# A change to a kernel

A Trainium2 kernel in Tile for eight cores. Each change is traced through the code before it is run; then its result is given, and at the end why.

## The inputs

From the reference program:

~~~python
D_MODEL = 1024
BATCH = 1
SEQ = 512
DEPTH = 1
D_RNN = D_MODEL
RNN_BLOCKS = 16
RNN_BLOCK_W = D_RNN // RNN_BLOCKS
CONV_W = 4
LRU_C = 8.0
HEAD_DIM = 64
N_Q_HEADS = D_MODEL // HEAD_DIM
N_KV_HEADS = 4
GQA_GROUP = N_Q_HEADS // N_KV_HEADS
WINDOW = 128
ATTN_BLOCK = WINDOW
ROPE_THETA = 10000.0
Q_W = N_Q_HEADS * HEAD_DIM
KV_W = N_KV_HEADS * HEAD_DIM
D_FF = 4 * D_MODEL
PLE_DIM = 256
NORM_EPS = 1e-6
IN_WIDTHS = [D_RNN, D_RNN, Q_W, KV_W, KV_W, D_MODEL, D_MODEL]
IN_TOTAL = int(sum(IN_WIDTHS))
SPLIT_IDX = [int(v) for v in np.cumsum(IN_WIDTHS)[:-1]]
kernel_name = 'hybrid_rglru_swa_sink_gated_block'
_drawn_inputs = setup_float32
def setup_float32(seed: int = 0) -> dict:
    key = jax.random.key(0)
    ks = jax.random.split(key, 24)
    f32 = jnp.float32
    L = DEPTH
    def nrm(k, shape, scale):
        return jax.random.normal(k, shape, f32) * scale
    u = jax.random.uniform(ks[10], (L, D_RNN), f32, minval=0.9, maxval=0.999)
    s_a = u ** (1.0 / LRU_C)
    lru_lambda = jnp.log(s_a) - jnp.log1p(-s_a)
    return {
        'x': nrm(ks[0], (BATCH, SEQ, D_MODEL), 1.0),
        'p': nrm(ks[1], (DEPTH, BATCH, SEQ, PLE_DIM), 1.0),
        'g_mix': 1.0 + nrm(ks[2], (L, D_MODEL), 0.02),
        'w_in': nrm(ks[3], (L, D_MODEL, IN_TOTAL), D_MODEL ** -0.5),
        'conv_w': nrm(ks[4], (L, CONV_W, D_RNN), CONV_W ** -0.5),
        'conv_b': nrm(ks[5], (L, D_RNN), 0.01),
        'w_rg': nrm(ks[6], (L, RNN_BLOCKS, RNN_BLOCK_W, RNN_BLOCK_W), RNN_BLOCK_W ** -0.5),
        'b_rg': nrm(ks[7], (L, D_RNN), 0.01),
        'w_ig': nrm(ks[8], (L, RNN_BLOCKS, RNN_BLOCK_W, RNN_BLOCK_W), RNN_BLOCK_W ** -0.5),
        'b_ig': nrm(ks[9], (L, D_RNN), 0.01),
        'lru_lambda': lru_lambda,
        'w_rnn_proj': nrm(ks[11], (L, D_RNN, D_MODEL), D_RNN ** -0.5),
        'q_gain': 1.0 + nrm(ks[12], (L, HEAD_DIM), 0.02),
        'k_gain': 1.0 + nrm(ks[13], (L, HEAD_DIM), 0.02),
        'sinks': nrm(ks[14], (L, N_Q_HEADS), 0.5),
        'w_attn_proj': nrm(ks[15], (L, Q_W, D_MODEL), Q_W ** -0.5),
        'w_out': nrm(ks[16], (L, D_MODEL, D_MODEL), D_MODEL ** -0.5),
        'g_mlp': 1.0 + nrm(ks[17], (L, D_MODEL), 0.02),
        'w_up': nrm(ks[18], (L, D_MODEL, D_FF), D_MODEL ** -0.5),
        'w_down': nrm(ks[19], (L, D_FF, D_MODEL), D_FF ** -0.5),
        'g_ple': 1.0 + nrm(ks[20], (L, D_MODEL), 0.02),
        'w_ple_gate': nrm(ks[21], (L, D_MODEL, D_MODEL), D_MODEL ** -0.5),
        'w_ple_proj': nrm(ks[22], (L, PLE_DIM, D_MODEL), PLE_DIM ** -0.5),
    }
def setup_float32(seed=0):
    import zlib
    import numpy as np
    out = dict(_drawn_inputs(seed))
    spreads = {}
    factors = {'g_mix': 7.687,
     'conv_b': 9.256,
     'b_rg': 57.987,
     'b_ig': 51.896,
     'q_gain': 8.0,
     'k_gain': 8.0,
     'sinks': 64.0,
     'g_mlp': 17.072,
     'g_ple': 200.0,
     'w_ple_gate': 29.144,
     'p': 8.0,
     'w_ple_proj': 8.0}
    for name, (base, spread) in spreads.items():
        noise = np.random.default_rng([zlib.crc32(name.encode()), seed]).standard_normal(out[name].shape)
        drawn = base * np.exp(spread * noise) if base else spread * noise
        out[name] = __import__('jax').numpy.asarray(drawn.astype(out[name].dtype))
    for name, factor in factors.items():
        out[name] = (out[name] * factor).astype(out[name].dtype)
    return out
def setup_inputs():
    return {k: jnp.asarray(v).astype(jnp.bfloat16) for k, v in setup_float32(0).items()}
~~~

## The kernel

This version passes the check below.

~~~python
import numpy as np
import concourse.bass as bass
import concourse.tile as tile
from concourse import mybir
from concourse.masks import make_identity
AF = mybir.ActivationFunctionType
ALU = mybir.AluOpType
AX = mybir.AxisListType
BF = mybir.dt.bfloat16
F32 = mybir.dt.float32
ALL = ("core_a", "core_b", "hbm")
GROUPS = [list(range(8))]
EPS = 1e-6
NEG = -1e30
def input_shard_spec():
    return {
        "x": (None, ALL, None),
        "conv_w": (None, None, ALL),
        "conv_b": (None, ALL),
        "w_rg": (None, ALL, None, None),
        "b_rg": (None, ALL),
        "w_ig": (None, ALL, None, None),
        "b_ig": (None, ALL),
        "lru_lambda": (None, ALL),
        "w_rnn_proj": (None, None, ALL),
        "sinks": (None, ALL),
        "w_attn_proj": (None, None, ALL),
        "w_out": (None, None, ALL),
        "g_mlp": (None, ALL),
        "w_up": (None, None, ALL),
        "w_down": (None, ALL, None),
        "g_ple": (None, ALL),
        "w_ple_gate": (None, None, ALL),
        "w_ple_proj": (None, None, ALL),
    }
def _tables():
    inv = 10000.0 ** (-np.arange(0, 64, 2, dtype=np.float32) / np.float32(64))
    ang = np.arange(512, dtype=np.float32)[:, None] * inv[None, :].astype(np.float32)
    c, s = np.cos(ang).astype(np.float32), np.sin(ang).astype(np.float32)
    both = np.stack([c.reshape(4, 128, 32), s.reshape(4, 128, 32)], 0)
    return np.ascontiguousarray(both.transpose(2, 0, 1, 3).reshape(128, 256))
def kernel(tc, ins, outs):
    nc = tc.nc
    out = outs[0]
    V, S, G, T = nc.vector, nc.scalar, nc.gpsimd, nc.tensor
    ET = mybir.EngineType
    table = nc.inline_tensor(_tables())
    with (
        tc.tile_pool(name="w", bufs=1) as wp,
        tc.tile_pool(name="ex", bufs=1) as xp,
        tc.tile_pool(name="sb", bufs=1) as sp,
        tc.tile_pool(name="tmp", bufs=2) as tp,
        tc.tile_pool(name="ps", bufs=1, space=bass.MemoryType.PSUM) as pp,
    ):
        ring = [0]
        def bank(name, b, shape=(128, 512), dt=F32):
            return pp.tile(list(shape), dt, name=name, tag=f"b{b}", bufs=1)
        def mm(name, shape=(128, 512), dt=F32):
            ring[0] += 1
            return bank(name, ring[0] % 6, shape, dt)
        def tps(name, shape=(128, 1024)):
            return pp.tile(list(shape), BF, name=name, tag="tp", bufs=2)
        def sb(name, shape, dt=F32):
            return sp.tile(list(shape), dt, name=name)
        xh = [xp.tile([128, 4, 8, 64], BF, name=f"xh{c}") for c in range(2)]
        xo = xp.tile([64, 8, 128], BF, name="xo")
        CH = ((0, 128), (128, 256), (256, 512))
        u_all, m_all, h_all = ([xp.tile([128, 8, hi - lo], BF, name=f"{n}_all{c}") for c, (lo, hi) in enumerate(CH)]
                               for n in "umh")
        o_all = [xp.tile([128, 8, 256], BF, name=f"o_all{c}") for c in range(2)]
        s1_all = [xp.tile([128, 8, 2], F32, name=f"s1_all{c}") for c in range(2)]
        d_all = [xp.tile([128, 8, 128], BF, name=f"d_all{t}") for t in range(4)]
        x2_all = [xp.tile([128, 8, 128], BF, name=f"x2_all{t}") for t in range(4)]
        s2_all = [xp.tile([128, 8, 1], F32, name=f"s2_all{t}") for t in range(4)]
        y_all = [xp.tile([128, 8, 128], BF, name=f"y_all{t}") for t in range(4)]
        shared = xh + [xo] + u_all + o_all + m_all + h_all + s1_all + d_all + x2_all + s2_all + y_all
        xs = sb("xs", (128, 512), BF)
        gmb = sb("gmb", (128, 512), BF)
        nc.sync.dma_start(out=xs[:], in_=ins["x"][0].rearrange("t (h c) -> h t c", h=2))
        nc.sync.dma_start(out=gmb[:], in_=ins["g_mix"][0].rearrange("(h c) -> h c", h=2).unsqueeze(1).broadcast_to([2, 64, 512]))
        pid = nc.scalar.partition_id()
        w_in = ins["w_in"][0]
        def cols(dst, start, n, eng):
            eng.dma_start(out=dst, in_=w_in[:, bass.ds(start, n)].rearrange("(k p) f -> p k f", p=128))
        wx, wg, wga, wgb = (wp.tile([128, 8, 128], BF, name=n) for n in ("wx", "wg", "wga", "wgb"))
        wqkv = wp.tile([128, 8, 256], BF, name="wqkv")
        cols(wx[:], pid * 128, 128, nc.scalar)
        cols(wqkv[:, :, 0:128], pid * 128 + 2048, 128, nc.scalar)
        wkv = w_in[:, 3072:3584].rearrange("(k p) (a f) -> p k a f", p=128, a=2)
        gain = sb("gain", (128, 2, 64), BF)
        nc.sync.dma_start(out=gain[:, 0, :], in_=ins["q_gain"][0:1, :].broadcast_to([128, 64]))
        nc.sync.dma_start(out=gain[:, 1, :], in_=ins["k_gain"][0:1, :].broadcast_to([128, 64]))
        tab = sb("tab", (128, 2, 4, 32))
        nc.sync.dma_start(out=tab[:].rearrange("p a t d -> p (a t d)"), in_=table[:, :])
        vec = sb("vec", (10, 128), BF)
        for i, n in enumerate(("g_mlp", "g_ple")):
            nc.sync.dma_start(out=vec[8 + i:9 + i, :], in_=ins[n][0:1, :])
        wgs = sb("wgs", (128, 2, 64), BF)
        sink_b = sb("sink_b", (128, 2), BF)
        xt = sb("xt", (64, 8, 128), BF)
        idb = sb("idb", (128, 128), BF)
        onec = sb("onec", (128, 1))
        pm = sb("pm", (128, 2, 64))
        mhalf = sb("mhalf", (128, 6))
        zero = sb("zero", (128, 128), BF)
        v_sb = sb("v_sb", (128, 4, 65), BF)
        V.memset(zero[:], 0.0)
        epsc = sb("epsc", (128, 1))
        V.memset(epsc[:], EPS)
        V.memset(mhalf[:], -0.5)
        V.memset(onec[:], 1.0)
        oneb = sb("oneb", (128, 1), BF)
        V.memset(oneb[:], 1.0)
        one8 = sb("one8", (128, 8))
        V.memset(one8[:], 1.0)
        V.memset(v_sb[:, :, 64:65], 1.0)
        with tc.collective(
            replica_groups=GROUPS, sems=len(shared), shared_outs=[a[:] for a in shared]
        ) as cc, tc.manual_schedule(engines={ET.PE, ET.Activation, ET.DVE, ET.Pool, ET.SP}):
            sem = dict(zip([a.name for a in shared], cc.sems))
            def exchange(dst, src, **pattern):
                inc = cc.remote_dma_broadcast_einops(dst[:], src, remote_sem=sem[dst.name], **pattern)
                cc.wait_inc(sem[dst.name], inc, acquire=[dst[:]])
            def gather(dst, src):
                exchange(dst, src, repeat="R p f -> S p R f")
            def a2a(dst, src):
                exchange(dst, src, rearrange="R p S f -> S p R f")
            make_identity(nc, idb[:])
            for i, n in enumerate(("conv_b", "b_rg", "b_ig", "lru_lambda")):
                G.dma_start(out=vec[i:i + 1, :], in_=ins[n][0:1, :])
            G.dma_start(out=vec[4:8, :], in_=ins["conv_w"][0])
            G.dma_start(out=wgs[:, 0, :], in_=ins["w_rg"][0].rearrange("b i j -> (b i) j"))
            G.dma_start(out=wgs[:, 1, :], in_=ins["w_ig"][0].rearrange("b i j -> (b i) j"))
            G.dma_start(out=sink_b[:], in_=ins["sinks"][0:1, :].broadcast_to([128, 2]))
            dum = sb("dum", (128, 1))
            S.activation(dum[:], onec[:], AF.Sqrt)
            wps = bank("warm", 5)
            def spin(n):
                w = wps
                for i in range(n):
                    T.matmul(w[:, 0:128], zero[:], zero[:], start=True, stop=True)
            ssx = sb("ssx", (128, 1))
            jx = tp.tile([128, 512], BF, name="jx", bufs=1)
            V.tensor_tensor_reduce(out=jx[:], in0=xs[:], in1=xs[:], scale=1.0, scalar=0.0,
                                   op0=ALU.mult, op1=ALU.add, accum_out=ssx[:])
            for h in range(2):
                hs = slice(64 * h, 64 * h + 64)
                V.tensor_copy(pm[hs, :, :], idb[hs, hs].unsqueeze(1).broadcast_to([64, 2, 64]))
            sxp = bank("sxp", 0, (128, 1))
            spin(12)
            T.matmul(sxp[:], pm[:].rearrange("p a b -> p (a b)"), ssx[:], start=True, stop=True)
            rx = sb("rx", (128, 1))
            S.activation(rx[:], sxp[:], AF.Sqrt, scale=1.0 / 1024, bias=epsc[:])
            V.reciprocal(rx[:], rx[:])
            spin(9)
            hx = sb("hx", (128, 512), BF)
            hxT = [sb(f"hxT{c}", (128, 4, 64), BF) for c in range(2)]
            for c in range(2):
                cs = slice(256 * c, 256 * c + 256)
                V.scalar_tensor_tensor(out=hx[:, cs], in0=xs[:, cs], scalar=rx[:], in1=gmb[:, cs],
                                       op0=ALU.mult, op1=ALU.mult)
            for c in range(2):
                hps = tps(f"hps{c}", (128, 256))
                for j in range(2):
                    T.transpose(hps[:, 128 * j:128 * j + 128], hx[:, 256 * c + 128 * j:256 * c + 128 * j + 128], idb[:])
                V.tensor_copy(hxT[c][:].rearrange("p a b -> p (a b)"), hps[:])
                exchange(xh[c], hxT[c][:], repeat="R p c t -> S p c R t")
            G.memset(wqkv[0:1, 0, 128:129], 0.0)
            pid2 = nc.sync.partition_id()
            for a in range(2):
                nc.sync.dma_start(out=wqkv[:, :, 128 + 64 * a:192 + 64 * a],
                                  in_=wkv[:, :, a, bass.ds((pid2 // 2) * 64, 64)])
            cols(wg[:], pid2 * 128 + 1024, 128, nc.sync)
            cols(wga[:], pid2 * 128 + 3584, 128, nc.sync)
            cols(wgb[:], pid2 * 128 + 4608, 128, nc.sync)
            nc.sync.dma_start(out=xt[:].rearrange("p s f -> p (s f)"), in_=ins["x"][0])
            p_sb = sb("p_sb", (128, 4, 256), BF)
            nc.sync.dma_start(out=p_sb[:], in_=ins["p"][0, 0].rearrange("(t p) f -> p t f", p=128))
            def load_w(name, key, n, k=8):
                w = wp.tile([128, k, n], BF, name=name)
                nc.sync.dma_start(out=w[:], in_=ins[key][0].rearrange("(k p) f -> p k f", p=128))
                return w
            wpp = load_w("wpp", "w_ple_proj", 128, 2)
            wrp = load_w("wrp", "w_rnn_proj", 128)
            wap = load_w("wap", "w_attn_proj", 128)
            wo = load_w("wo", "w_out", 128)
            wu = load_w("wu", "w_up", 512)
            wd = wp.tile([128, 4, 1024], BF, name="wd")
            wd_in = ins["w_down"][0].rearrange("(k p) f -> p k f", p=128)
            wpg = wp.tile([128, 8, 128], BF, name="wpg")
            spin(10)
            hT = {}
            for c in range(2):
                for j in range(2):
                    for h in range(2):
                        hT[4 * h + 2 * c + j] = xh[c][:, 2 * j + h].rearrange("p r t -> p (r t)")
            KO = [0, 4, 1, 5, 2, 6, 3, 7]
            vps = tps("vps", (128, 10))
            T.transpose(vps[:], vec[:], idb[0:10, 0:10])
            spin(10)
            cv = sb("cv", (128, 10))
            sp_ = sb("sp_", (128, 1))
            hb = sb("hb", (128, 2))
            c8 = sb("c8", (128, 1))
            gq = sb("gq", (128, 2, 64))
            V.tensor_scalar(out=gq[:, 0, :], in0=gain[:, 0, :], scalar1=0.125, scalar2=None, op0=ALU.mult)
            V.tensor_copy(gq[:, 1, :], gain[:, 1, :])
            gn = sb("gn", (128, 2, 32))
            V.tensor_scalar(out=gn[:], in0=gq[:, :, 32:64], scalar1=-1.0, scalar2=None, op0=ALU.mult)
            rc = sb("rc", (128, 4, 3, 64))
            rs = sb("rs", (128, 4, 3, 64))
            for h, g in ((0, 0), (1, 0), (2, 1)):
                bc = [128, 4, 32]
                V.tensor_mul(rc[:, :, h, 0:32], tab[:, 0], gq[:, g:g + 1, 0:32].broadcast_to(bc))
                V.tensor_mul(rc[:, :, h, 32:64], tab[:, 0], gq[:, g:g + 1, 32:64].broadcast_to(bc))
                V.tensor_mul(rs[:, :, h, 0:32], tab[:, 1], gn[:, g:g + 1, :].broadcast_to(bc))
                V.tensor_mul(rs[:, :, h, 32:64], tab[:, 1], gq[:, g:g + 1, 0:32].broadcast_to(bc))
                if h == 0:
                    V.tensor_copy(cv[:], vps[:])
                    V.tensor_scalar(out=hb[:], in0=cv[:, 1:3], scalar1=0.5, scalar2=None, op0=ALU.mult)
                    S.activation(sp_[:], cv[:, 3:4], AF.Softplus, scale=-1.0)
                    S.activation(dum[:], sp_[:], AF.Tanh)
            V.tensor_scalar(out=c8[:], in0=sp_[:], scalar1=-8.0, scalar2=None, op0=ALU.mult)
            sink = sb("sink", (128, 2, 2))
            nsink = sb("nsink", (128, 2, 2))
            V.tensor_copy(sink[:], sink_b[:].unsqueeze(1).broadcast_to([128, 2, 2]))
            V.tensor_scalar(out=nsink[:], in0=sink[:], scalar1=-1.0, scalar2=None, op0=ALU.mult)
            id2 = sb("id2", (64, 64), BF)
            V.tensor_scalar(out=id2[:], in0=idb[0:64, 0:64], scalar1=2.0, scalar2=None, op0=ALU.mult)
            gh = sb("gh", (128, 1))
            V.tensor_scalar(out=gh[:], in0=cv[:, 8:9], scalar1=0.5, scalar2=None, op0=ALU.mult)
            wrg, wig = sb("wrg", (128, 128), BF), sb("wig", (128, 128), BF)
            for w, i in ((wrg, 0), (wig, 1)):
                G.memset(w[:], 0.0)
                for b in range(2):
                    G.tensor_copy(w[64 * b:64 * b + 64, 64 * b:64 * b + 64], wgs[64 * b:64 * b + 64, i, :])
            mask = sb("mask", (128, 2, 128))
            G.memset(mask[:], 0.0)
            G.affine_select(out=mask[:, 0, :], in_=mask[:, 0, :], compare_op=ALU.is_ge, fill=NEG, base=-1,
                            pattern=[[1, 128]], channel_multiplier=-1)
            G.affine_select(out=mask[:, 1, :], in_=mask[:, 1, :], compare_op=ALU.is_ge, fill=NEG, base=0,
                            pattern=[[-1, 128]], channel_multiplier=1)
            def z_part(ps, w, ks):
                for k in ks:
                    T.matmul(ps[:], w[:, k, :], hT[k], start=(k == KO[0]), stop=(k == KO[-1]))
            qps_ = [bank(f"qkv{i}", 1 + i, (128, 2, 256)) for i in range(2)]
            def qkv_mm(p, i, ks):
                t = 2 * p + i
                for k in ks:
                    T.matmul(qps_[p][:, i, :], hT[k][:, t * 128:(t + 1) * 128], wqkv[:, k, :],
                             start=(i == 0 and k == KO[0]), stop=(i == 1 and k == KO[-1]))
            zx = bank("zx", 0)
            z_part(zx, wx, KO[:4])
            z_part(zx, wx, KO[4:])
            for lo in (0, 128):
                for t in range(2):
                    for k in KO:
                        T.matmul(qps_[0][:, t, lo:lo + 128], hT[k][:, t * 128:(t + 1) * 128], wqkv[:, k, lo:lo + 128],
                                 start=(lo == 0 and t == 0 and k == KO[0]), stop=(lo == 128 and t == 1 and k == KO[-1]))
            qkv_mm(1, 0, KO)
            xc = sb("xc", (128, 512))
            S.activation(xc[:], zx[:], AF.Identity, scale=cv[:, 7:8], bias=cv[:, 0:1])
            xcb = sb("xcb", (128, 512), BF)
            for d in range(1, 4):
                dst = xc if d < 3 else xcb
                V.scalar_tensor_tensor(out=dst[:, d:512], in0=zx[:, 0:512 - d], scalar=cv[:, 7 - d:8 - d],
                                       in1=xc[:, d:512], op0=ALU.mult, op1=ALU.add)
                if d == 2:
                    G.tensor_copy(xcb[:, 0:3], xc[:, 0:3])
            qT = sb("qT", (128, 4, 128), BF)
            kT = sb("kT", (128, 4, 128), BF)
            rq_, ro_ = {}, {}
            def qk_square(p):
                ps = qps_[p]
                sq = tp.tile([128, 6, 64], F32, name="sq")
                S.activation(sq[:].rearrange("p (a b) d -> p a (b d)", a=2), ps[:, :, 0:192], AF.Square)
                return sq
            def v_copy(p):
                S.activation(v_sb[:, 2 * p:2 * p + 2, 0:64], qps_[p][:, :, 192:256], AF.Copy)
            def qk_sum(p, sq):
                ss = tp.tile([128, 6], F32, name="ss")
                V.tensor_reduce(out=ss[:], in_=sq[:], axis=AX.X, op=ALU.add)
                rq = tp.tile([128, 2, 3], F32, name="rq")
                rq_[p] = rq
                ss_[p] = ss
                if p == 0:
                    k_rstd(0)
            ss_ = {}
            def k_rstd(p):
                rq, ss = rq_[p], ss_[p]
                rf = rq[:].rearrange("p a b -> p (a b)")
                G.tensor_scalar(out=rf, in0=ss[:], scalar1=1.0 / 64, scalar2=EPS, op0=ALU.mult, op1=ALU.add)
                G.tensor_tensor(out=rq[:, :, 2], in0=rq[:, :, 2], in1=mhalf[:, 0:2], op=ALU.pow)
            def q_rstd(p):
                rq = rq_[p]
                G.tensor_tensor(out=rq[:, :, 0:2], in0=rq[:, :, 0:2],
                                in1=mhalf[:, 0:4].rearrange("p (a b) -> p a b", a=2), op=ALU.pow)
            def rope_t1(p):
                t1 = tp.tile([128, 2, 3, 64], F32, name="t1")
                t2 = tp.tile([128, 2, 3, 64], F32, name="t2")
                qr = tp.tile([128, 2, 3, 64], BF, name="qr")
                ro_[p] = (t1, t2, qr)
                V.tensor_mul(t1[:], qps_[p][:, :, 0:192].rearrange("p t (h d) -> p t h d", h=3),
                             rc[:, 2 * p:2 * p + 2])
            def rope_t2(p, halves=(0, 1)):
                t1, t2, qr = ro_[p]
                ps = qps_[p][:, :, 0:192].rearrange("p t (h d) -> p t h d", h=3)
                ts_ = slice(2 * p, 2 * p + 2)
                for a in halves:
                    lo, hi = 32 * a, 32 - 32 * a
                    V.tensor_mul(t2[:, :, :, lo:lo + 32], ps[:, :, :, hi:hi + 32], rs[:, ts_, :, lo:lo + 32])
            def q_add(p):
                t1, t2, qr = ro_[p]
                V.tensor_add(qr[:, :, 0:2, :], t1[:, :, 0:2, :], t2[:, :, 0:2, :])
            def k_scale(p):
                t1, t2, qr = ro_[p]
                G.tensor_add(t1[:, :, 2, :], t1[:, :, 2, :], t2[:, :, 2, :])
                G.tensor_mul(qr[:, :, 2, :], t1[:, :, 2, :], rq_[p][:, :, 2:3].broadcast_to([128, 2, 64]))
            def q_T(p):
                t1, t2, qr = ro_[p]
                qps = tps(f"qps{p}", (128, 2, 128))
                for i in range(2):
                    T.transpose(qps[:, i, :], qr[:, i, 0:2, :].rearrange("p h d -> p (h d)"), idb[:])
                kq_[p] = [(qT, qps)]
            def k_T(p):
                t1, t2, qr = ro_[p]
                kps = tps(f"kps{p}", (128, 2, 128))
                for i in range(2):
                    for h in range(2):
                        T.transpose(kps[64 * h:64 * h + 64, i, :], qr[:, i, 2, :], idb[:])
                kq_[p].append((kT, kps))
            kq_ = {}
            def kq_copy(p, which=(0, 1)):
                for w in which:
                    dst, src = kq_[p][w]
                    V.tensor_copy(dst[:, 2 * p:2 * p + 2, :], src[:])
            s_, pb_, es_ = {}, {}, {}
            def scores(c):
                ss_ = []
                for h in range(2):
                    hs = slice(64 * h, 64 * h + 64)
                    sps = bank(f"sps{c}{h}", h + c, (128, 2, 256))
                    for i in range(2):
                        n = 2 * c + i
                        if n == 0:
                            T.matmul(sps[:, 0, 128:256], qT[hs, 0, :], kT[hs, 0, :], start=True, stop=True)
                        else:
                            T.matmul(sps[:, i, :], qT[hs, n, :], kT[hs, n - 1:n + 1, :].rearrange("p a b -> p (a b)"),
                                     start=True, stop=True)
                    ss_.append(sps)
                s_[c] = ss_
            mx_ = {}
            def max_i(c, i):
                if i == 0:
                    mx_[c] = (tp.tile([128, 2, 2], F32, name="mx"), tp.tile([128, 2, 2, 256], F32, name="sv"))
                mx, sv = mx_[c]
                for h in range(2):
                    lo = 128 if 2 * c + i == 0 else 0
                    V.tensor_tensor_reduce(out=sv[:, i, h, lo:256], in0=s_[c][h][:, i, lo:256],
                                           in1=mask[:].rearrange("p a b -> p (a b)")[:, lo:256],
                                           scale=1.0, scalar=NEG, op0=ALU.add, op1=ALU.max,
                                           accum_out=mx[:, i, h:h + 1])
            def max_fin(c, fill=(None, None)):
                mx, sv = mx_[c]
                nm = tp.tile([128, 2, 2], F32, name="nm")
                V.scalar_tensor_tensor(out=nm[:], in0=mx[:], scalar=-1.0, in1=rq_[c][:, :, 0:2],
                                       op0=ALU.mult, op1=ALU.mult)
                if fill[0]:
                    fill[0]()
                V.tensor_tensor(out=nm[:], in0=nm[:], in1=nsink[:], op=ALU.min)
                if fill[1]:
                    fill[1]()
                ea = tp.tile([128, 2, 2], F32, name="ea")
                V.tensor_add(ea[:], nm[:], sink[:])
                s_[c] = (sv, nm, ea)
            def exps(c):
                sv, nm, ea = s_[c]
                pb = tp.tile([128, 2, 2, 256], BF, name="pb")
                for i in range(2):
                    for h in range(2):
                        lo = 128 if 2 * c + i == 0 else 0
                        S.activation(pb[:, i, h, lo:256], sv[:, i, h, lo:256], AF.Exp, bias=nm[:, i, h:h + 1],
                                     scale=rq_[c][:, i, h:h + 1])
                S.activation(ea[:], ea[:], AF.Exp)
                pb_[c] = pb
            o_sb = [sb(f"o_sb{c}", (128, 256), BF) for c in range(2)]
            pT_s = {}
            def p_T(c, parts=(0, 1)):
                pb = pb_[c]
                if 0 in parts:
                    pT_s[c] = tp.tile([128, 2, 2, 2, 128], BF, name="pT")
                pT = pT_s[c]
                for i in parts:
                    lo = 1 if 2 * c + i == 0 else 0
                    pps = tps(f"pps{c}{i}", (128, 2, 2, 128))
                    for h in range(2):
                        for a in range(lo, 2):
                            T.transpose(pps[:, h, a, :], pb[:, i, h, a * 128:(a + 1) * 128], idb[:])
                    V.tensor_copy(pT[:, i, :, lo:2, :], pps[:, :, lo:2, :])
            ops_ = {}
            def pv_mm(c):
                pT = pT_s[c]
                ops = bank("ops0", 0, (128, 2, 2, 65)) if c == 0 else mm("ops1", (128, 2, 2, 65))
                for i in range(2):
                    n = 2 * c + i
                    for h in range(2):
                        for a in range(1 if n == 0 else 0, 2):
                            T.matmul(ops[:, i, h, :], pT[:, i, h, a, :], v_sb[:, n - 1 + a, :],
                                     start=(a == 1 if n == 0 else a == 0), stop=(a == 1))
                ops_[c] = ops
            def pv_out(c):
                ops = ops_[c]
                ea = s_[c][2]
                den = tp.tile([128, 2, 2], F32, name="den")
                V.tensor_add(den[:], ops[:, :, :, 64], ea[:])
                V.reciprocal(den[:], den[:])
                ot = tp.tile([128, 2, 2, 64], BF, name="ot")
                V.tensor_mul(ot[:], ops[:, :, :, 0:64], den[:].unsqueeze(3).broadcast_to([128, 2, 2, 64]))
                ot_[c] = ot
            ot_ = {}
            otp_ = {}
            def o_T_mm(c):
                ot = ot_[c]
                otp = tps(f"otp{c}", (128, 2, 128))
                for i in range(2):
                    T.transpose(otp[:, i, :], ot[:, i].rearrange("p h d -> p (h d)"), idb[:])
                otp_[c] = otp
            def o_T(c):
                V.tensor_copy(o_sb[c][:], otp_[c][:].rearrange("p a b -> p (a b)"))
            eh = sb("eh", (128, 4, 128))
            def embed():
                pT_ = sb("pT_", (128, 2, 512), BF)
                ps = tps("ptp", (128, 2, 512))
                for k in range(2):
                    for t in range(4):
                        T.transpose(ps[:, k, t * 128:(t + 1) * 128], p_sb[:, t, k * 128:(k + 1) * 128], idb[:])
                return pT_, ps
            def embed_b():
                eps_ = bank("eps", 0)
                for t in range(4):
                    for k in range(2):
                        T.matmul(eps_[:, t * 128:(t + 1) * 128], pT_[:, k, t * 128:(t + 1) * 128], wpp[:, k, :],
                                 start=(k == 0), stop=(k == 1))
                S.activation(eh[:].rearrange("p t c -> p (t c)"), eps_[:], AF.Copy, scale=0.5)
            sq0 = qk_square(0)
            v_copy(0)
            gr, gi = bank("gr", 3), bank("gi", 4)
            T.matmul(gr[:], wrg[:], xcb[:], start=True, stop=True)
            T.matmul(gi[:], wig[:], xcb[:], start=True, stop=True)
            qkv_mm(1, 1, KO)
            qk_sum(0, sq0)
            thr, thi = sb("thr", (128, 512)), sb("thi", (128, 512))
            S.activation(thr[:], gr[:], AF.Tanh, bias=hb[:, 0:1], scale=0.5)
            a2 = sb("a2", (128, 512))
            S.activation(a2[:], thr[:], AF.Exp, bias=c8[:], scale=c8[:])
            hm = thr
            av = a2
            bt = thi
            zg = bank("zg", 5)
            rope_t1(0)
            rope_t2(0)
            q_add(0)
            k_scale(0)
            q_T(0)
            kq_copy(0, (0,))
            V.tensor_scalar(out=hm[:], in0=a2[:], scalar1=1.0, scalar2=-1e-30, op0=ALU.subtract, op1=ALU.min)
            z_part(zg, wg, KO[:1])
            k_T(0)
            kq_copy(0, (1,))
            q_rstd(0)
            z_part(zg, wg, KO[1:3])
            scores(0)
            z_part(zg, wg, KO[3:])
            S.activation(av[:], a2[:], AF.Sqrt)
            S.activation(hm[:], hm[:], AF.Sqrt, scale=-0.25)
            rope_t1(1)
            max_i(0, 0)
            max_i(0, 1)
            max_fin(0, (lambda: rope_t2(1, (0,)), lambda: rope_t2(1, (1,))))
            q_add(1)
            exps(0)
            S.activation(thi[:], gi[:], AF.Tanh, bias=hb[:, 1:2], scale=0.5)
            gl = sb("gl", (128, 512))
            S.activation(gl[:], zg[:], AF.Square, scale=float(np.sqrt(0.044715)))
            sq1_ = qk_square(1)
            v_copy(1)
            zga, zgb = bank("zga", 3), bank("zgb", 4)
            z_part(zga, wga, KO[:4])
            q_T(1)
            p_T(0, (0,))
            kq_copy(1, (0,))
            z_part(zga, wga, KO[4:6])
            p_T(0, (1,))
            V.scalar_tensor_tensor(out=bt[:], in0=thi[:], scalar=1.0, in1=xcb[:], op0=ALU.add, op1=ALU.mult)
            G.tensor_mul(bt[:], bt[:], hm[:])
            z_part(zga, wga, KO[6:])
            pv_mm(0)
            z_part(zgb, wgb, KO[:4])
            def gelu_tanh(c):
                cs = slice(256 * c, 256 * c + 256)
                V.scalar_tensor_tensor(out=gl[:, cs], in0=gl[:, cs], scalar=1.0, in1=zg[:, cs], op0=ALU.add, op1=ALU.mult)
                S.activation(gl[:, cs], gl[:, cs], AF.Tanh, scale=float(np.sqrt(2 / np.pi)))
            hr = xc
            u_sb = sb("u_sb", (128, 512), BF)
            def lru_out(c):
                cs = slice(256 * c, 256 * c + 256)
                V.tensor_tensor_scan(hr[:, cs], av[:, cs], bt[:, cs], 0.0 if c == 0 else hr[:, 255:256],
                                     op0=ALU.mult, op1=ALU.add)
            def gelu_out(c):
                cs = slice(256 * c, 256 * c + 256)
                V.scalar_tensor_tensor(out=gl[:, cs], in0=gl[:, cs], scalar=1.0, in1=zg[:, cs], op0=ALU.add, op1=ALU.mult)
            def u_out(c):
                cs = slice(256 * c, 256 * c + 256)
                V.scalar_tensor_tensor(out=u_sb[:, cs], in0=gl[:, cs], scalar=0.5, in1=hr[:, cs], op0=ALU.mult, op1=ALU.mult)
                for k, (lo, hi) in enumerate(CH):
                    if lo // 256 == c:
                        gather(u_all[k], u_sb[:, lo:hi])
            pv_out(0)
            qk_sum(1, sq1_)
            o_T_mm(0)
            o_T(0)
            gather(o_all[0], o_sb[0][:])
            k_rstd(1)
            k_scale(1)
            q_rstd(1)
            gelu_tanh(0)
            gelu_tanh(1)
            sga, sgb = sb("sga", (128, 512)), sb("sgb", (128, 512))
            S.activation(sga[:], zga[:], AF.Tanh, scale=0.5)
            z_part(zgb, wgb, KO[4:6])
            pT_, ptp = embed()
            S.activation(pT_[:], ptp[:], AF.Copy)
            z_part(zgb, wgb, KO[6:])
            k_T(1)
            lru_out(0)
            gelu_out(0)
            lru_out(1)
            u_out(0)
            gelu_out(1)
            kq_copy(1, (1,))
            scores(1)
            u_out(1)
            S.activation(sgb[:], zgb[:], AF.Tanh, scale=0.5)
            embed_b()
            a2a(xo, xt[:])
            max_i(1, 0)
            x1ps_ = {}
            m1_, m2_ = {}, {}
            def yb_mm(c):
                yb = bank("yb0", 3, (128, 256)) if c == 0 else mm("yb1", (128, 256))
                for r in range(8):
                    T.matmul(yb[:], wap[:, r, :], o_all[c][:, r, :], start=(r == 0), stop=(r == 7))
                m2 = tp.tile([128, 256], F32, name="m2")
                V.scalar_tensor_tensor(out=m2[:], in0=sgb[:, 256 * c:256 * c + 256], scalar=1.0, in1=yb[:],
                                       op0=ALU.add, op1=ALU.mult)
                m2_[c] = m2
            def ya_mm(c):
                lo, hi = CH[c]
                ya = bank(f"ya{c}", 4 + c, (128, hi - lo)) if c < 2 else bank("ya2", 4, (128, 256))
                for r in range(8):
                    T.matmul(ya[:], wrp[:, r, :], u_all[c][:, r, :], start=(r == 0), stop=(r == 7))
                m1 = sb(f"m1{c}", (128, hi - lo))
                V.scalar_tensor_tensor(out=m1[:], in0=sga[:, lo:hi], scalar=1.0, in1=ya[:],
                                       op0=ALU.add, op1=ALU.mult)
                m1_[c] = m1
            def merge(c):
                lo, hi = CH[c]
                mg = sb(f"mg{c}", (128, hi - lo), BF)
                V.tensor_add(mg[:], m1_[c][:], m2_[lo // 256][:, lo % 256:lo % 256 + hi - lo])
                gather(m_all[c], mg[:])
            def x1_id(c):
                lo, hi = CH[c]
                ps = bank(f"x1ps{c}", 3 * c, (128, hi - lo)) if c < 2 else mm("x1ps2", (128, 256))
                for i in range((hi - lo) // 64):
                    T.matmul(ps[:, i * 64:(i + 1) * 64], xo[:, lo // 64 + i, :], id2[:], start=(i == 0), stop=False)
                x1ps_[c] = ps
            x1b = sb("x1b", (128, 512), BF)
            sq1 = sb("sq1", (128, 512), BF)
            def out_proj(c):
                lo, hi = CH[c]
                ps = x1ps_[c]
                for r in range(8):
                    T.matmul(ps[:], wo[:, r, :], m_all[c][:, r, :], start=False, stop=(r == 7))
                hg = sb(f"hg{c}", (128, hi - lo), BF)
                V.tensor_scalar(out=hg[:], in0=ps[:], scalar1=gh[:], scalar2=None, op0=ALU.mult)
                gather(h_all[c], hg[:])
            def x1_keep(c):
                lo, hi = CH[c]
                S.activation(sq1[:, lo:hi], x1ps_[c][:], AF.Square, scale=0.5)
                V.tensor_scalar(out=x1b[:, lo:hi], in0=x1ps_[c][:], scalar1=0.5, scalar2=None, op0=ALU.mult)
            def stats1(c):
                stp = mm(f"stp{c}", (128, 2))
                for i in range(2):
                    T.matmul(stp[:, i:i + 1], sq1[:, (2 * c + i) * 128:(2 * c + i + 1) * 128], oneb[:], start=True, stop=True)
                st = tp.tile([128, 2], F32, name="st")
                V.tensor_copy(st[:], stp[:])
                gather(s1_all[c], st[:])
            ff_ = [tp.tile([128, 4, 256], BF, name="ff") for c in range(2)]
            def up(c, ms):
                lo, hi = CH[c]
                ff = ff_[lo // 256]
                for m in ms:
                    ups = mm(f"ups{c}{m}", (128, hi - lo))
                    for r in range(8):
                        T.matmul(ups[:], wu[:, r, m * 128:(m + 1) * 128], h_all[c][:, r, :],
                                 start=(r == 0), stop=(r == 7))
                    rl = tp.tile([128, 256], F32, name="rl")
                    S.activation(rl[:, 0:hi - lo], ups[:], AF.Relu)
                    V.scalar_tensor_tensor(out=ff[:, m, lo % 256:lo % 256 + hi - lo], in0=ups[:], scalar=0.0,
                                           in1=rl[:, 0:hi - lo], op0=ALU.max, op1=ALU.mult)
            def rstd1(c):
                r1 = tp.tile([128, 2], F32, name="r1")
                V.tensor_reduce(out=r1[:], in_=s1_all[c][:].rearrange("p r t -> p t r"), axis=AX.X, op=ALU.add)
                V.tensor_scalar(out=r1[:], in0=r1[:], scalar1=1.0 / 1024, scalar2=EPS, op0=ALU.mult, op1=ALU.add)
                V.reciprocal(r1[:], r1[:])
                return r1
            def down(t, r1, mid=None):
                i = t % 2
                ff = ff_[t // 2]
                dsb = tp.tile([128, 8, 128], BF, name="dsb")
                df = dsb[:].rearrange("p s f -> p (s f)")
                for lo, hi in ((0, 512), (512, 1024)) if t < 3 else ((0, 512), (512, 768), (768, 1024)):
                    if lo and mid is not None:
                        mid()
                    dps = mm(f"dps{t}{lo}", (128, hi - lo))
                    for m in range(4):
                        T.matmul(dps[:], ff[:, m, i * 128:(i + 1) * 128], wd[:, m, lo:hi],
                                 start=(m == 0), stop=(m == 3))
                    if lo == 0 or hi == 768:
                        S.activation(df[:, lo:hi], dps[:], AF.Copy, scale=r1[:, i:i + 1])
                    else:
                        V.tensor_scalar(out=df[:, lo:hi], in0=dps[:], scalar1=r1[:, i:i + 1], scalar2=None,
                                        op0=ALU.mult)
                a2a(d_all[t], dsb[:])
            x2k_, xx_, gps_, r2_ = {}, {}, {}, {}
            dp_ = {}
            def pair(t, eng):
                dp = tp.tile([128, 4, 128], BF, name="dp")
                eng.tensor_tensor(out=dp[:], in0=d_all[t][:, 0:4, :], in1=d_all[t][:, 4:8, :], op=ALU.add)
                dp_[t] = (dp, 4)
            def quad(t, eng):
                dq = tp.tile([128, 2, 128], BF, name="dq")
                eng.tensor_tensor(out=dq[:], in0=dp_[t][0][:, 0:2, :], in1=dp_[t][0][:, 2:4, :], op=ALU.add)
                dp_[t] = (dq, 2)
            def sum_mm(t):
                ts_ = slice(t * 128, (t + 1) * 128)
                d, n = dp_[t] if t in dp_ else (d_all[t], 8)
                xx = mm(f"xx{t}", (128, 128))
                T.matmul(xx[:], idb[:], x1b[:, ts_], start=True, stop=False)
                for r in range(n):
                    T.matmul(xx[:], d[:, r, :], idb[:], start=False, stop=(r == n - 1))
                xy = mm(f"xy{t}", (128, 128))
                T.matmul(xy[:], x1b[:, ts_], idb[:], start=True, stop=False)
                for r in range(n):
                    T.matmul(xy[:], idb[:], d[:, r, :], start=False, stop=(r == n - 1))
                xx_[t] = (xx, xy)
            def sum_out(t):
                xx, xy = xx_[t]
                x2g = tp.tile([128, 128], BF, name="x2g")
                V.tensor_scalar(out=x2g[:], in0=xx[:], scalar1=cv[:, 9:10], scalar2=None, op0=ALU.mult)
                gather(x2_all[t], x2g[:])
                jk = tp.tile([128, 128], F32, name="jk")
                st2 = tp.tile([128, 1], F32, name="st2")
                S.activation(jk[:], xy[:], AF.Square, accum_out=st2[:])
                gather(s2_all[t], st2[:])
            def keep(t):
                x2k = tp.tile([128, 128], F32, name="x2k", bufs=4)
                V.tensor_copy(x2k[:], xx_[t][1][:])
                x2k_[t] = x2k
            def gate_mm(t):
                gps = mm(f"gps{t}", (128, 128))
                for r in range(8):
                    T.matmul(gps[:], x2_all[t][:, r, :], wpg[:, r, :], start=(r == 0), stop=(r == 7))
                gps_[t] = gps
            def rstd2(t):
                r2 = tp.tile([128, 1], F32, name="r2", bufs=4)
                j2 = tp.tile([128, 8], F32, name="j2")
                V.tensor_tensor_reduce(out=j2[:], in0=s2_all[t][:].rearrange("p r t -> p (r t)"), in1=one8[:],
                                       scale=4.0 / 1024, scalar=4.0 * EPS, op0=ALU.mult, op1=ALU.add,
                                       accum_out=r2[:])
                G.tensor_tensor(out=r2[:], in0=r2[:], in1=mhalf[:, 0:1], op=ALU.pow)
                r2_[t] = r2
            th_ = {}
            def gate_th(t):
                th = tp.tile([128, 128], F32, name="th")
                S.activation(th[:], gps_[t][:], AF.Tanh, scale=r2_[t][:])
                th_[t] = th
            def gate_out(t):
                th = th_[t]
                V.scalar_tensor_tensor(out=th[:], in0=th[:], scalar=1.0, in1=eh[:, t, :], op0=ALU.add, op1=ALU.mult)
                yo = tp.tile([128, 128], BF, name="yo")
                V.tensor_add(yo[:], th[:], x2k_[t][:])
                gather(y_all[t], yo[:])
            def store(t):
                nc.sync.dma_start(out=out[0, t * 128:(t + 1) * 128, :],
                                  in_=y_all[t][:].rearrange("p r f -> p (r f)"))
            yb_mm(0)
            ya_mm(0)
            merge(0)
            ya_mm(1)
            merge(1)
            G.memset(wd[0:1, 0, 0:1], 0.0)
            nc.sync.dma_start(out=wd[:, 0:1, :], in_=wd_in[:, 0:1, :])
            max_i(1, 1)
            max_fin(1)
            exps(1)
            x1_id(0)
            x1_id(1)
            ya_mm(2)
            out_proj(0)
            p_T(1, (0,))
            out_proj(1)
            p_T(1, (1,))
            pv_mm(1)
            pv_out(1)
            up(0, range(1))
            o_T_mm(1)
            o_T(1)
            gather(o_all[1], o_sb[1][:])
            G.memset(wd[0:1, 1, 0:1], 0.0)
            nc.sync.dma_start(out=wd[:, 1:4, :], in_=wd_in[:, 1:4, :])
            x1_keep(0)
            x1_keep(1)
            up(0, range(1, 2))
            stats1(0)
            up(0, range(2, 4))
            yb_mm(1)
            merge(2)
            G.memset(wpg[0:1, 0, 0:1], 0.0)
            nc.sync.dma_start(out=wpg[:], in_=ins["w_ple_gate"][0].rearrange("(k p) f -> p k f", p=128))
            up(1, range(4))
            r10 = rstd1(0)
            def proj2():
                x1_id(2)
                out_proj(2)
            down(0, r10, proj2)
            x1_keep(2)
            down(1, r10)
            stats1(1)
            pair(0, G)
            quad(0, G)
            up(2, range(4))
            pair(1, G)
            quad(1, G)
            r11 = rstd1(1)
            sum_mm(0)
            sum_out(0)
            keep(0)
            down(2, r11)
            sum_mm(1)
            sum_out(1)
            keep(1)
            rstd2(0)
            down(3, r11)
            pair(2, V)
            gate_mm(0)
            gate_th(0)
            rstd2(1)
            gate_out(0)
            gate_mm(1)
            gate_th(1)
            sum_mm(2)
            sum_out(2)
            keep(2)
            sum_mm(3)
            sum_out(3)
            gate_out(1)
            rstd2(2)
            gate_mm(2)
            gate_th(2)
            store(0)
            keep(3)
            rstd2(3)
            gate_out(2)
            store(1)
            gate_mm(3)
            gate_th(3)
            gate_out(3)
            store(2)
            store(3)
~~~

## The check

Each version is built for the chip and then run in the instruction-level simulator with its race detector on. The run must end, and the outputs must be finite and agree with the reference within bounds. A version can fail by a data race, a semaphore race, a deadlock, NaN or inf, wrong values, a read of memory that it has not written, or a refusal by the build. The simulator fills memory that was never written with NaN and refuses most reads of bytes that still belong to an earlier tile. Tile gives a tile its slot at its first write; tiles of one tag take their slots in the order in which the code first writes them, while other ready work may be reordered; a deadlock over slots is found when the kernel is built. The race detector takes semaphore waits and drains, with what follows from them, as order. Queue order serves between TensorE's matmuls and transposes, except in the row-tile case below; on another engine it does not order a compute instruction's write after an earlier compute instruction's read, whatever the distance. It also counts as data races, when nothing orders them, two engines on one PSUM bank and 32-partition quadrant, reads included; two matmuls from different row tiles of one tiling mode into one bank and quadrant; and two Pool instructions in which different Q7 cores both read or both write the same 16 partitions, the cores being counted from each operand's start partition. A wait on an engine's compute instruction covers its earlier compute instructions. Most reads of SBUF or PSUM bytes last written under another tensor's name are refused, padding included.

## Change 1, to the kernel above

~~~diff
--- before.py
+++ after.py
@@ -400,7 +400,7 @@
             ops_ = {}
             def pv_mm(c):
                 pT = pT_s[c]
-                ops = bank("ops0", 0, (128, 2, 2, 65)) if c == 0 else mm("ops1", (128, 2, 2, 65))
+                ops = bank("ops0", 0, (128, 2, 2, 65)) if c == 0 else bank("ops1", 5, (128, 2, 2, 65))
                 for i in range(2):
                     n = 2 * c + i
                     for h in range(2):
@@ -521,29 +521,29 @@
             o_T(0)
             gather(o_all[0], o_sb[0][:])
             k_rstd(1)
-            k_scale(1)
-            q_rstd(1)
             gelu_tanh(0)
-            gelu_tanh(1)
             sga, sgb = sb("sga", (128, 512)), sb("sgb", (128, 512))
             S.activation(sga[:], zga[:], AF.Tanh, scale=0.5)
             z_part(zgb, wgb, KO[4:6])
             pT_, ptp = embed()
             S.activation(pT_[:], ptp[:], AF.Copy)
             z_part(zgb, wgb, KO[6:])
-            k_T(1)
+            def spinb(b, n):
+                w = bank("spin", b)
+                for i in range(n):
+                    T.matmul(w[:, 0:128], zero[:], zero[:], start=True, stop=True)
+            spinb(0, 14)
             lru_out(0)
             gelu_out(0)
+            u_out(0)
+            gelu_tanh(1)
             lru_out(1)
-            u_out(0)
             gelu_out(1)
-            kq_copy(1, (1,))
-            scores(1)
+            S.activation(sgb[:], zgb[:], AF.Tanh, scale=0.5)
             u_out(1)
-            S.activation(sgb[:], zgb[:], AF.Tanh, scale=0.5)
-            embed_b()
+            k_scale(1)
+            q_rstd(1)
             a2a(xo, xt[:])
-            max_i(1, 0)
             x1ps_ = {}
             m1_, m2_ = {}, {}
             def yb_mm(c):
@@ -695,35 +695,42 @@
                 nc.sync.dma_start(out=out[0, t * 128:(t + 1) * 128, :],
                                   in_=y_all[t][:].rearrange("p r f -> p (r f)"))
             yb_mm(0)
+            k_T(1)
+            kq_copy(1, (1,))
             ya_mm(0)
             merge(0)
+            scores(1)
             ya_mm(1)
             merge(1)
             G.memset(wd[0:1, 0, 0:1], 0.0)
             nc.sync.dma_start(out=wd[:, 0:1, :], in_=wd_in[:, 0:1, :])
+            embed_b()
+            max_i(1, 0)
             max_i(1, 1)
             max_fin(1)
             exps(1)
+            spinb(0, 6)
             x1_id(0)
             x1_id(1)
+            out_proj(0)
             ya_mm(2)
-            out_proj(0)
+            out_proj(1)
             p_T(1, (0,))
-            out_proj(1)
+            up(0, range(1))
             p_T(1, (1,))
+            up(0, range(1, 2))
+            x1_keep(0)
+            x1_keep(1)
             pv_mm(1)
             pv_out(1)
-            up(0, range(1))
+            up(0, range(2, 3))
             o_T_mm(1)
             o_T(1)
             gather(o_all[1], o_sb[1][:])
             G.memset(wd[0:1, 1, 0:1], 0.0)
             nc.sync.dma_start(out=wd[:, 1:4, :], in_=wd_in[:, 1:4, :])
-            x1_keep(0)
-            x1_keep(1)
-            up(0, range(1, 2))
             stats1(0)
-            up(0, range(2, 4))
+            up(0, range(3, 4))
             yb_mm(1)
             merge(2)
             G.memset(wpg[0:1, 0, 0:1], 0.0)
~~~

### Trace

1. The diff, hunk by hunk.
- Hunk 1: `ops1` moves from the ring (`mm`) to fixed tag b5, so every later `mm` gets a ring number one lower.
- Hunk 2: `k_scale(1)`, `q_rstd(1)` (Pool), `gelu_tanh(1)` and `u_out(0)` move; `sgb` goes before `u_out(1)`; `k_T(1)`, `kq_copy(1,(1,))`, `scores(1)`, `embed_b()`, `max_i(1,0)` leave this place. `spinb` is new, writing a tile "spin" under tag b0.
- Hunk 3: the removed calls return among `yb_mm(0)`, `ya_mm`, `merge`; `spinb(0, 6)` comes before `x1_id(0)`; `out_proj(0)`, `up(0, ...)`, `x1_keep` and `ya_mm(2)` are reordered.

2. Tag b0 in written order: `zx`, `sps00`, `ops0`, spin, `eps`, spin, `x1ps0`, then ring tiles. Is each earlier tile's last reader written before the next first write?
- `ops0`: its readers, the add and multiply in `pv_out(0)`, precede `spinb(0, 14)`.
- `eps`: its reader, the ACT copy into `eh`, is inside `embed_b()`, ahead of `spinb(0, 6)`.
- Spin has no reader, and the next writers, `eps` and `x1ps0`, are also TensorE.
No waiting cycle arises on b0.

3. Row tiles on b0: spin uses `zero` with K=128, then `x1_id(0)` uses `xo[:, ...]` with K=64. Is that a collision? The rule concerns different row tiles of one tiling mode; a full 128-row matmul and a 64-row one are different modes. The accumulation itself mixes them, since `out_proj` adds K=128 matmuls to the K=64 result. TensorE order serves here.

4. Accumulation: does a spin with `start=True` clear bits that a group still needs? The Trainium skill's PSUM page says that a first matmul clears the whole 2 KiB bank over its quadrants. Both spins end before `x1_id(0)` opens its group. Between `x1_id(0)` and `out_proj(0)` only `x1_id(1)` runs, on b3; between `x1_id(1)` and `out_proj(1)` run `out_proj(0)` on b0 and `ya_mm(2)` on b4. The partial sums survive.

5. Ring by hand.
- `ups00` #1 b1 and `ups01` #2 b2 follow `sps10`, `sps11`, whose readers `max_i(1,0)` and `max_i(1,1)` come earlier.
- `ops1` b5 follows `ya1`, read by `m1` in `ya_mm(1)`.
- `ups02` #3 b3 follows `x1ps1`. Its readers are `hg` and `x1_keep(1)`; the latter now stands before `pv_mm(1)`, so before #3.
- `stp0` #4 b4 follows `ya2`, read in `ya_mm(2)`.
- `ups03` #5 b5 follows `ops1`, read in `pv_out(1)`.
- `yb1` #6 b0 follows `x1ps0`, read by `x1_keep(0)`.

6. Middle of the ring: `up(1)` is #7–10, b1–b4. `dps00` #11 b5, `x1ps2` #12 b0, `dps0512` #13 b1, `down(1)` #14–15 b2, b3, `stp1` #16 b4. `up(2)` #17–20 takes b5, b0, b1, b2; b0 is free because `x1_keep(2)` precedes. `sum_mm(0)` #21–22 b3, b4; `down(2)` #23–24 b5, b0; `sum_mm(1)` #25–26 b1, b2.

7. End of the ring: `down(3)` #27–29 b3, b4, b5; b4 held `xy0`, read by `keep(0)` before. `gate_mm(0)` #30 b0, `gate_mm(1)` #31 b1. `sum_mm(2)` #32–33 b2, b3, with `xy1` already read by `keep(1)`. `sum_mm(3)` #34–35 b4, b5; gates #36 b0, #37 b1, after `gate_th(0)` and `gate_th(1)`. Nowhere does a first write precede a last reader.

8. Tag tp (two slots): `otp0`, `ptp`, `kps1`, `pps10`, `pps11`, `otp1`. `kps1` needs `otp0` read: `o_T(0)`. `pps10` needs `ptp`: the ACT copy to `pT_`. `pps11` needs `kps1`: `kq_copy(1, (1,))`, right after `k_T(1)`. Each is earlier.

9. Values in the moved LRU part: `gelu_tanh(1)` still precedes `gelu_out(1)`, and `lru_out(1)` follows `lru_out(0)`, whose `hr[:, 255:256]` it reads. `u_out(0)` needs only columns 0–255, which `lru_out(0)` and `gelu_out(0)` wrote; it sends pieces 0 and 1, and `u_out(1)` sends piece 2.

10. Attention part: `k_scale(1)` follows `k_rstd(1)` and precedes `k_T(1)`; `q_rstd(1)` precedes `max_fin(1)`, which reads `rq_[1]`. `kq_copy` precedes `scores(1)`, and that precedes `max_i(1,0)`. `sgb` is written before `yb_mm(0)` reads it, and `eh` long before `gate_out`. `zero` is filled by `V.memset` at the start.

11. Exchanges: can a remote wait close a cycle? Each destination keeps its own semaphore and single exchange. `out_proj(0)` waits for `m_all[0]`, sent in `merge(0)`; `up(0, range(1))` waits for `h_all[0]`, sent in `out_proj(0)`; `yb_mm(1)` waits for `o_all[1]`. All eight cores run the same order, and every send precedes its consumer. The bodies of the collective calls are not printed, but the sends and waits stay paired.

12. Weighed: tile dependencies supply the waits, and every slot reuse checked runs forward. The riskiest new access is `ups02` on b3 over `x1ps1`; `x1_keep(1)`, moved ahead of `pv_mm(1)`, closes it. The forecast is a pass.

Verdict before the run: it passes the check (chance of passing: 92 in 100).

### Result

The version passed the check.

## Why change 1 passed

A near version deadlocked:

~~~text
concourse.bass_interp.DeadlockException: Deadlock detected!
Tile ops1_784 (needed by I-785, InstMatmult from kernel.py::408) is waiting for a slot of tag 'b3' of pool 'ps' (bufs=1); all of that tag's slots are held by x1ps1_709.
If the tiles on a line above must be live at the same time, raise bufs= for their tag or give some of them another tag.
Core 0, ins I-786, InstMatmult from kernel.py::408 deadlocked waiting for instruction I-785, InstMatmult from kernel.py::408 to start in instruction I-786
Core 0, ins I-787, InstMatmult from kernel.py::408 deadlocked waiting for instruction I-786, InstMatmult from kernel.py::408 to start in instruction I-787
[cut]
~~~

From that version to this one:

~~~diff
--- before.py
+++ after.py
@@ -401,5 +401,5 @@
             def pv_mm(c):
                 pT = pT_s[c]
-                ops = bank("ops0", 0, (128, 2, 2, 65)) if c == 0 else mm("ops1", (128, 2, 2, 65))
+                ops = bank("ops0", 0, (128, 2, 2, 65)) if c == 0 else bank("ops1", 5, (128, 2, 2, 65))
                 for i in range(2):
                     n = 2 * c + i
@@ -720,4 +720,6 @@
             p_T(1, (1,))
             up(0, range(1, 2))
+            x1_keep(0)
+            x1_keep(1)
             pv_mm(1)
             pv_out(1)
@@ -728,6 +730,4 @@
             G.memset(wd[0:1, 1, 0:1], 0.0)
             nc.sync.dma_start(out=wd[:, 1:4, :], in_=wd_in[:, 1:4, :])
-            x1_keep(0)
-            x1_keep(1)
             stats1(0)
             up(0, range(3, 4))
~~~

The change could most easily have broken on bank tag `b3`, held by `x1ps1` until `x1_keep(1)` has read it.

In the near version `ops1` came from `mm`. The ring gave `ups00` #1, `ups01` #2 and `ops1` #3, so `b3`. The message says exactly this: `ops1_784` waits for tag 'b3', held by `x1ps1_709`. The rest of the cycle is likely this: `x1_keep(1)` was written after `pv_out(1)` and `o_T(1)`, and its `V.tensor_scalar` sits behind `V.tensor_add(den[:], ops...)` on DVE, which needs the `ops1` that cannot start.

Two edits remove it. `bank("ops1", 5, ...)` puts `ops1` behind `ya1`, which `ya_mm(1)` has already read. `x1_keep(1)` now stands before `pv_mm(1)`, so `ups02`, now #3 on `b3`, finds the bank released. With the first edit alone, `ups02` would wait on `x1_keep(1)` behind `o_T(1)`, whose `o_T_mm(1)` queues behind `ups02` (not run).

In the kernel before the change `ops1` was #1 on `b1`, and `x1_keep(1)` preceded `ups01`, #3 on `b3`. The deciding rule, one slot per tag with `bufs=1`, comes from the code and the message.

On a chip. No chip run of this version is shown, and a pass in the simulator leaves that open.

The trace in hindsight. The forecast was right, and step 5 decided it: "`ups02` #3 b3 follows `x1ps1`", with `x1_keep(1)` before `pv_mm(1)`. Step 12 names the same line.

Step 1 is false: "every later `mm` gets a ring number one lower". `stp0` is #4 before and after, and `ups02` goes from #5 to #3, because `stats1(0)` also moved relative to it.

Step 2 is incomplete: "Tag b0 in written order: `zx`" omits `sxp`, written first on `b0` and read by the `rx` activation. The ring counts in steps 5 to 7, up to #37, recount correctly.

Step 11 leans on collective bodies that are not printed. The pass settles, for the checker, the K=128 and K=64 mixing of step 3 and the exchange order.

To carry over. When matmul, DVE and evacuation calls are reordered under `manual_schedule` over a ring of single-slot PSUM tags, recount the ring and check that the last reader of each tag's old tile is queued before any instruction on that engine which needs the new tile or work queued behind it.
